# A change to a kernel

A Trainium2 kernel in Tile. Each change is traced through the code before it is run; then its result is given, and at the end why.

## The inputs

From the reference program:

~~~python
D_MODEL = 1024
BATCH = 1
SEQ = 1024
DEPTH = 1
CHUNK = 64
Q_BLOCK = 128
MLA_HEADS = 8
QK_NOPE_DIM = 64
QK_ROPE_DIM = 32
V_HEAD_DIM = 64
Q_LORA_RANK = 256
KV_LORA_RANK = 128
ATTN_WIDTH = MLA_HEADS * V_HEAD_DIM
CONV_WIDTH = D_MODEL - ATTN_WIDTH
CONV_GROUPS = 8
SHORT_CONV_K = 3
D_FF = 2816
FFN_CONV_K = 3
ROPE_THETA = 10000.0
RMS_EPS = 1e-6
LN_EPS = 1e-5
DEEPNORM_ALPHA = (2.0 * DEPTH) ** 0.25
DEEPNORM_BETA = (8.0 * DEPTH) ** -0.25
IN_PROJ_WIDTH = Q_LORA_RANK + KV_LORA_RANK + QK_ROPE_DIM + 3 * CONV_WIDTH
kernel_name = 'hybrid_mla_shortconv_convffn_block'
_first_inputs = setup_inputs
~~~

The reference program's inputs, by name, type and shape:

~~~text
x: float32 [1, 1024, 1024]
c: float32 [1, 1024]
positions: int32 [1, 1024]
w_ada: float32 [1, 1024, 6144]
b_ada: float32 [1, 6144]
w_in: float32 [1, 1024, 1952]
q_norm_g: float32 [1, 256]
w_q_up: float32 [1, 256, 768]
kv_norm_g: float32 [1, 128]
w_kv_up: float32 [1, 128, 1024]
conv_w: float32 [1, 3, 512]
conv_b: float32 [1, 512]
out_norm_g: float32 [1, 1024]
w_out: float32 [1, 1024, 1024]
ln1_g: float32 [1, 1024]
ln1_b: float32 [1, 1024]
w_up: float32 [1, 1024, 5632]
ffn_conv_w: float32 [1, 3, 5632]
ffn_conv_b: float32 [1, 5632]
w_down: float32 [1, 2816, 1024]
ln2_g: float32 [1, 1024]
ln2_b: float32 [1, 1024]
~~~

## The kernel

This version passes the check below.

~~~python
from contextlib import ExitStack
import numpy as np
import concourse.bass as bass
import concourse.tile as tile
from concourse import mybir
from concourse._compat import with_exitstack
from concourse.masks import make_identity
F32 = mybir.dt.float32
F32R = mybir.dt.float32r
AF = mybir.ActivationFunctionType
ALU = mybir.AluOpType
PSUM = bass.MemoryType.PSUM
P = 128
S = 1024
D = 1024
KD = D // P
NT = S // P
H = 8
FF = 2816
NFF = FF // P
RMS_EPS = 1e-6
LN_EPS = 1e-5
ALPHA = 2.0 ** 0.25
QK_SCALE = 96.0 ** -0.5
MAGIC = 1.5 * 2.0 ** 23
C_C = 0
C_BM = 8
C_BF = 24
C_QG = C_BF + 32
C_KVG = C_QG + 2
C_OG = C_KVG + 1
C_CW = C_OG + 8
C_CB = C_CW + 12
C_FW = C_CB + 4
C_FB = C_FW + 3 * 2 * NFF
C_N = C_FB + 2 * NFF
R_G1, R_B1, R_G2, R_B2 = range(4)
def two_pi_parts():
    from math import floor
    num = 62831853071795864769252867665590057683943387987502
    den = 10 ** 49
    scaled = (num << 120) // den
    def part(v, bits):
        sh = max(v.bit_length() - bits, 0)
        return (v >> sh) << sh
    a = part(scaled, 12)
    b = part(scaled - a, 12)
    c = part(scaled - a - b, 24)
    f = lambda v: float(v) / float(1 << 120)
    return f(a), f(b), f(c)
@with_exitstack
def block_kernel(ctx: ExitStack, tc: tile.TileContext, a: dict, out: bass.AP, dbg=None):
    nc = tc.nc
    V, A, G, T, SP = nc.vector, nc.scalar, nc.gpsimd, nc.tensor, nc.sync
    dbg = dbg or {}
    def dump(name, t):
        if name in dbg:
            SP.dma_start(out=dbg[name], in_=t)
    f = lambda t: t.bitcast(F32)
    def pool_(name, bufs=1, side="left", **kw):
        p = tc.tile_pool(name=name, bufs=bufs, side=side, reuse_waits="tile", **kw)
        return p, p.__enter__()
    def close(*ps):
        for p in ps:
            p.__exit__(None, None, None)
    def psum(name):
        p = tc.tile_pool(name=name, bufs=1, space=PSUM, reuse_waits="tile")
        return p, p.__enter__()
    cp, const = pool_("const")
    cols = const.tile([P, C_N], F32, name="cols")
    SP.dma_start(out=cols, in_=a["cols"])
    kcol = const.tile([P, 2], F32, name="kcol")
    ident = const.tile([P, P], F32, name="ident")
    make_identity(nc, ident)
    ones = const.tile([P, P], F32R, name="ones")
    bd = const.tile([P, P], F32R, name="bd")
    V.memset(f(ones), 1.0)
    V.memset(f(bd), 0.0)
    V.memset(f(bd[0:64, 0:64]), 1.0)
    V.memset(f(bd[64:128, 64:128]), 1.0)
    ones1 = const.tile([P, 1], F32, name="ones1")
    V.memset(ones1, 1.0)
    mhalf = const.tile([P, 1], F32, name="mhalf")
    V.memset(mhalf, -0.5)
    rms_eps = const.tile([P, 1], F32, name="rms_eps")
    V.memset(rms_eps, RMS_EPS)
    halfpi = const.tile([P, 1], F32, name="halfpi")
    V.memset(halfpi, float(np.float32(np.pi / 2)))
    modm = const.tile([P, KD, 2], F32, name="modm")
    modr = const.tile([P, 4, KD], F32, name="modr")
    cact = const.tile([P, KD], F32, name="cact")
    def col(i):
        return cols[:, i:i + 1]
    def flat(t):
        return t.rearrange("p a b -> p (a b)")
    def split(src, h, l, he=A, le=G):
        if he is A:
            A.copy(h, src)
        else:
            he.tensor_copy(h, src)
        le.tensor_tensor(l, src, f(h), op=ALU.subtract)
    def ln_stats(pool, src, tag):
        st = pool.tile([P, 2, 6], F32, tag=tag + "st", name=tag + "st", bufs=2)
        for i in range(2):
            V.bn_stats(out=st[:, i, :], in_=src[:, i * 512:(i + 1) * 512])
        mv = pool.tile([P, 2], F32, tag=tag + "mv", name=tag + "mv", bufs=4)
        V.bn_aggr(out=mv, in_=st)
        rs = pool.tile([P, 1], F32, tag=tag + "rs", name=tag + "rs", bufs=4)
        G.tensor_scalar(out=rs, in0=mv[:, 1:2], scalar1=1.0, scalar2=LN_EPS, op0=ALU.mult, op1=ALU.add)
        G.tensor_tensor(rs, rs, mhalf, op=ALU.pow)
        return mv[:, 0:1], rs
    def ln_apply_act(pool, out_, src, mu, rs, tag):
        nb = pool.tile([P, 1], F32, tag=tag + "nb", name=tag + "nb", bufs=4)
        V.scalar_tensor_tensor(out=nb, in0=mu, scalar=-1.0, in1=rs, op0=ALU.mult, op1=ALU.mult)
        A.activation(out=out_, in_=src, func=AF.Identity, scale=rs, bias=nb)
    def lnexp_table():
        tc.keep_in_program_order(A.preload_act_table_set("natural_log_exp_and_others"))
    def rms_apply(pool, name, tiles, gcols, onesm, n, pstile, sq_pool=False):
        W = 512
        sq = []
        for i, t in enumerate(tiles):
            q32 = pool.tile([P, W], F32, tag="t0", name=f"{name}q{i}", bufs=2)
            if sq_pool:
                G.tensor_tensor(q32, t, t, op=ALU.mult)
            else:
                A.activation(out=q32, in_=t, func=AF.Square)
            qh = pool.tile([P, W], F32R, tag="qh", name=f"{name}qh{i}", bufs=1)
            ql = pool.tile([P, W], F32R, tag="ql", name=f"{name}ql{i}", bufs=1)
            split(q32, qh, ql, he=V)
            sq.append((qh, ql))
            ps = pstile(name + "p") if i == 0 else ps
            for j, q in enumerate((qh, ql)):
                T.matmul(out=ps, lhsT=onesm, rhs=q, start=i == 0 and j == 0, stop=i == len(tiles) - 1 and j == 1)
        r0 = pool.tile([P, W], F32, tag="t1", name=name + "r", bufs=1)
        A.activation(out=r0, in_=ps, func=AF.Ln, scale=1.0 / n, bias=rms_eps)
        A.activation(out=r0, in_=r0, func=AF.Exp, scale=-0.5)
        u = pool.tile([P, W], F32, tag="t0", name=name + "u", bufs=2)
        if sq_pool:
            G.tensor_tensor(u, r0, r0, op=ALU.mult)
        else:
            A.activation(out=u, in_=r0, func=AF.Square)
        V.scalar_tensor_tensor(out=u, in0=ps, scalar=n * RMS_EPS, in1=u, op0=ALU.add, op1=ALU.mult)
        G.tensor_scalar(out=u, in0=u, scalar1=-0.5 / n, scalar2=1.5, op0=ALU.mult, op1=ALU.add)
        G.tensor_tensor(r0, r0, u, op=ALU.mult)
        for t, g in zip(tiles, gcols):
            V.scalar_tensor_tensor(out=t, in0=t, scalar=g, in1=r0, op0=ALU.mult, op1=ALU.mult)
    yp, ypool = pool_("yp", side="right")
    y = ypool.tile([P, KD, S], F32, name="y")
    psA, big = psum("psA")
    hp, hpool = pool_("hp")
    hT = [[hpool.tile([P, KD, 512], F32R, name=f"hT{nm}{hf}") for nm in "hl"] for hf in range(2)]
    wp, wpool = pool_("wp", bufs=2)
    xp, xpool = pool_("xp", side="right")
    def bigtile(name, bufs=3):
        return big.tile([P, 2, 512], F32, tag="big", name=name, bufs=bufs)
    def tptile(name, bufs=2):
        return big.tile([P, 512], F32, tag="tp", name=name, bufs=bufs)
    def load_w(src, shape, name):
        n = int(np.prod(shape))
        raw = wpool.tile([P, 1024], F32, tag="wraw", name="r" + name, bufs=2)[:, 0:n]
        h = wpool.tile([P, 1024], F32R, tag="wh", name="h" + name)[:, 0:n]
        l = wpool.tile([P, 1024], F32R, tag="wl", name="l" + name)[:, 0:n]
        v = lambda t: t.rearrange("p (k c) -> p k c", k=shape[0])
        SP.dma_start(out=v(raw), in_=src)
        split(raw, h, l)
        return v(h), v(l)
    def load_x(t):
        xt = xpool.tile([P, D], F32, name=f"xn{t}")
        SP.dma_start(out=xt, in_=a["x"][t * P:(t + 1) * P, :])
        return xt
    def load_ada(j):
        t = xpool.tile([P, KD, 256], F32, tag="ada", name=f"ada{j}", bufs=3)
        SP.dma_start(out=t, in_=a["ada_m"][j])
        return t
    xn = [load_x(t) for t in range(4)]
    ada = [load_ada(0)]
    wq3 = [load_w(a["w_in_a"][t], (KD, P), f"wi{t}") for t in range(3)]
    xn += [load_x(t) for t in range(4, NT)]
    for j in range(1, KD):
        ada.append(load_ada(j))
    SP.dma_start(out=kcol, in_=a["kcol"])
    A.activation(out=cact, in_=cols[:, C_C:C_C + KD], func=AF.Silu)
    def norm_x(t):
        mu, rs = ln_stats(xpool, xn[t], "lna")
        ln_apply_act(xpool, xn[t], xn[t], mu, rs, "lna")
    def mod_col(j):
        acc = xpool.tile([P, 256], F32, tag="macc", name=f"macc{j}", bufs=2)
        V.tensor_scalar(out=acc, in0=ada[j][:, 0, :], scalar1=cact[:, 0:1], scalar2=None, op0=ALU.mult)
        for kt in range(1, KD):
            V.scalar_tensor_tensor(out=acc, in0=ada[j][:, kt, :], scalar=cact[:, kt:kt + 1], in1=acc,
                                   op0=ALU.mult, op1=ALU.add)
        mp = tptile(f"mp{j}")
        for i in range(2):
            T.matmul(out=mp[:, i:i + 1], lhsT=acc[:, i * P:(i + 1) * P], rhs=ones1, start=True, stop=True)
        V.tensor_scalar(out=modm[:, j, 0:1], in0=mp[:, 0:1], scalar1=col(C_BM + 2 * j), scalar2=1.0,
                        op0=ALU.add, op1=ALU.add)
        V.tensor_scalar(out=modm[:, j, 1:2], in0=mp[:, 1:2], scalar1=col(C_BM + 2 * j + 1), scalar2=None,
                        op0=ALU.add)
    def make_h(j, hf):
        hf32 = xpool.tile([P, 512], F32, tag="hf32", name=f"hf32_{j}{hf}", bufs=4)
        tp = tptile(f"tpa{j}{hf}")
        for q in range(4):
            T.transpose(tp[:, q * P:(q + 1) * P], xn[4 * hf + q][:, j * P:(j + 1) * P], ident)
        A.activation(out=hf32, in_=tp, func=AF.Identity, scale=modm[:, j, 0:1], bias=modm[:, j, 1:2])
        split(hf32, hT[hf][0][:, j, :], hT[hf][1][:, j, :])
    def mm3_w(ps, k, wh, wl, first, last, n_out=P, halves=(0, 1)):
        for i, (w, m) in enumerate(((wh, 0), (wh, 1), (wl, 0))):
            for hf in halves:
                T.matmul(out=ps[0:n_out, hf, :], lhsT=w[:, k, :], rhs=hT[hf][m][:, k, :],
                         start=first and i == 0, stop=last and i == 2)
    ps3 = [bigtile(f"pa{t}") for t in range(3)]
    mod_col(0)
    for t in range(4):
        norm_x(t)
    make_h(0, 0)
    for t in range(3):
        mm3_w(ps3[t], 0, *wq3[t], True, False, halves=(0,))
    for t in range(4, NT):
        norm_x(t)
    for j in range(KD):
        if j:
            mod_col(j)
            make_h(j, 0)
        make_h(j, 1)
        for t in range(3):
            mm3_w(ps3[t], j, *wq3[t], j == 0, j == KD - 1, halves=(1,) if j == 0 else (0, 1))
    dump("modm", modm)
    close(xp)
    pr, prpool = pool_("pr", side="right")
    cq_h = prpool.tile([P, 2, S], F32R, name="cq_h")
    cq_l = prpool.tile([P, 2, S], F32R, name="cq_l")
    ckv_h = prpool.tile([P, S], F32R, name="ckv_h")
    ckv_l = prpool.tile([P, S], F32R, name="ckv_l")
    cosT = prpool.tile([P, S], F32, name="cosT")
    sinT = prpool.tile([P, S], F32, name="sinT")
    kb = [[prpool.tile([104, S], F32R, name=f"kb{b}{nm}") for nm in "hl"] for b in range(3)]
    wsp, wspool = pool_("wsp", bufs=2, side="right")
    tmpA, ta = pool_("tmpA")
    def wsmall(src, k, name):
        raw = wspool.tile([P, 256], F32, tag="wsr", name=name + "r")[:, 0:k * P]
        h = wspool.tile([P, 256], F32R, tag="wsh", name=name + "h")[:, 0:k * P]
        l = wspool.tile([P, 256], F32R, tag="wsl", name=name + "l")[:, 0:k * P]
        v = lambda t: t.rearrange("p (k c) -> p k c", k=k)
        SP.dma_start(out=v(raw), in_=src)
        split(raw, h, l)
        return v(h), v(l)
    lnexp_table()
    qg = const.tile([P, 2], F32, name="qg")
    V.tensor_scalar(out=qg, in0=cols[:, C_QG:C_QG + 2], scalar1=QK_SCALE, scalar2=None, op0=ALU.mult)
    cq = []
    for t in range(3):
        c32 = y[:, t, :]
        A.copy(c32, flat(ps3[t]))
        cq.append(c32)
    for hf in range(2):
        sl = slice(hf * 512, (hf + 1) * 512)
        rms_apply(ta, f"rq{hf}", [cq[0][:, sl], cq[1][:, sl]], [qg[:, 0:1], qg[:, 1:2]], ones, 256, tptile)
        for t in range(2):
            split(cq[t][:, sl], cq_h[:, t, sl], cq_l[:, t, sl], le=V if t else G)
        rms_apply(ta, f"rk{hf}", [cq[2][:, sl]], [col(C_KVG)], ones, 128, tptile)
        split(cq[2][:, sl], ckv_h[:, sl], ckv_l[:, sl])
    dump("cq0", cq[0])
    dump("ckv", cq[2])
    pa, pb, pc = two_pi_parts()
    inv2pi = 1.0 / (2.0 * np.pi)
    posi = ta.tile([P, S], mybir.dt.int32, tag="gc", name="posi")
    SP.dma_start(out=posi, in_=a["pos"].partition_broadcast(P))
    ang = cosT
    V.tensor_copy(ang, posi)
    V.tensor_scalar(out=ang, in0=ang, scalar1=kcol[:, 0:1], scalar2=None, op0=ALU.mult)
    n1 = y[:, 3, :]
    n2 = sinT
    def rnd(o, src, s):
        V.tensor_scalar(out=o, in0=src, scalar1=s, scalar2=MAGIC, op0=ALU.mult, op1=ALU.add)
        V.tensor_scalar(out=o, in0=o, scalar1=-MAGIC, scalar2=None, op0=ALU.add)
    def sub(n, c):
        V.scalar_tensor_tensor(out=ang, in0=n, scalar=-c, in1=ang, op0=ALU.mult, op1=ALU.add)
    rnd(n1, ang, inv2pi / 1024.0)
    sub(n1, pa * 1024.0)
    sub(n1, pb * 1024.0)
    rnd(n2, ang, inv2pi)
    sub(n2, pa)
    sub(n2, pb)
    sub(n1, pc * 1024.0)
    sub(n2, pc)
    PI = float(np.float32(np.nextafter(np.float32(np.pi), np.float32(0))))
    V.tensor_scalar(out=ang, in0=ang, scalar1=-PI, scalar2=PI, op0=ALU.max, op1=ALU.min)
    V.scalar_tensor_tensor(out=n1, in0=ang, scalar=-1.0, in1=ang, op0=ALU.mult, op1=ALU.max)
    A.activation(out=sinT, in_=ang, func=AF.Sin, scale=kcol[:, 1:2])
    A.activation(out=cosT, in_=n1, func=AF.Sin, scale=-1.0, bias=halfpi)
    lnexp_table()
    dump("cosT", cosT)
    dump("sinT", sinT)
    def rope(pool, raw, n, name):
        for hf in range(2):
            sl = slice(hf * 512, (hf + 1) * 512)
            sw = pool.tile([P, 512], F32, tag="t0", name=name + "sw", bufs=2)
            for j in range(n // 32):
                for i in range(2):
                    SP.dma_start(out=sw[32 * j + 16 * i:32 * j + 16 * i + 16, :],
                                 in_=raw[32 * j + 16 - 16 * i:32 * j + 32 - 16 * i, sl])
            V.tensor_tensor(raw[0:n, sl], raw[0:n, sl], cosT[0:n, sl], op=ALU.mult)
            G.tensor_tensor(sw[0:n], sw[0:n], sinT[0:n, sl], op=ALU.mult)
            V.tensor_tensor(raw[0:n, sl], raw[0:n, sl], sw[0:n], op=ALU.add)
    psr = bigtile("psr")
    wr = load_w(a["w_in_r"], (KD, 32), "wir")
    for k in range(KD):
        mm3_w(psr, k, *wr, k == 0, k == KD - 1, n_out=32)
    kr = y[0:32, 3, :]
    A.copy(kr, flat(psr[0:32]))
    rope(ta, kr, 32, "kr")
    dump("kr", kr)
    kr_h = prpool.tile([P, S], F32R, tag="qrh", name="kr_h")
    kr_l = prpool.tile([P, S], F32R, tag="qrl", name="kr_l")
    split(kr, kr_h[0:32], kr_l[0:32])
    for b in range(3):
        for t, src in zip(kb[b], (kr_h, kr_l)):
            SP.dma_start(out=f(t[64:96, :]), in_=f(src[0:32]))
    def up(ps, w, rh, rl, nk):
        for k in range(nk):
            for i, (wt, m) in enumerate(((w[0], rh), (w[0], rl), (w[1], rh))):
                for hf in range(2):
                    T.matmul(out=ps[:, hf, :], lhsT=wt[:, k, :], rhs=m(k)[:, hf * 512:(hf + 1) * 512],
                             start=k == 0 and i == 0, stop=k == nk - 1 and i == 2)
    cqh, cql = (lambda k: cq_h[:, k, :]), (lambda k: cq_l[:, k, :])
    ckh, ckl = (lambda k: ckv_h), (lambda k: ckv_l)
    def rope_q(g, ps, qr, pool):
        up(ps, wsmall(a["wq_r"][g], 2, f"wqr{g}"), cqh, cql, 2)
        A.copy(qr, flat(ps))
        rope(pool, qr, P, f"qr{g}")
        qr_h = prpool.tile([P, S], F32R, tag="qrh", name=f"qrh{g}")
        qr_l = prpool.tile([P, S], F32R, tag="qrl", name=f"qrl{g}")
        split(qr, qr_h, qr_l)
        return qr_h, qr_l
    def nope_pair(nm, p_, ps):
        w, nk, m = (a["wq_n"], 2, (cqh, cql)) if nm == "q" else (a["wk"], 1, (ckh, ckl))
        up(ps, wsmall(w[p_], nk, f"w{nm}{p_}"), m[0], m[1], nk)
        ph = prpool.tile([P, S], F32R, tag="pairh", name=f"ph{nm}{p_}")
        pl = prpool.tile([P, S], F32R, tag="pairl", name=f"pl{nm}{p_}")
        A.copy(ph, flat(ps))
        V.tensor_tensor(pl, flat(ps), f(ph), op=ALU.subtract)
        return ph, pl
    def k_pair(p_, ps):
        pair = nope_pair("k", p_, ps)
        for hh in range(2):
            for d, s_ in zip(kb[(2 * p_ + hh) % 3], pair):
                SP.dma_start(out=f(d[0:64, :]), in_=f(s_[64 * hh:64 * hh + 64, :]))
    def q_pair(p_, ps):
        return nope_pair("q", p_, ps)
    def q_buffers(p_, pair, qr):
        for hh in range(2):
            dst = qb[(2 * p_ + hh) % 3]
            r = 32 * (2 * (p_ % 2) + hh)
            n = slice(64 * hh, 64 * hh + 64)
            for i in range(2):
                SP.dma_start(out=f(dst[i][0:64, :]), in_=f(pair[i][n, :]))
                SP.dma_start(out=f(dst[i][64:96, :]), in_=f(qr[i][r:r + 32, :]))
    def ada_rest(v):
        acc = y[:, 0, :]
        for kt in range(KD):
            raw = y[:, 1 + kt % 2, :]
            SP.dma_start(out=raw, in_=a["ada_r"][v, kt])
            s = cact[:, kt:kt + 1]
            if kt == 0:
                V.tensor_scalar(out=acc, in0=raw, scalar1=s, scalar2=None, op0=ALU.mult)
            else:
                V.scalar_tensor_tensor(out=acc, in0=raw, scalar=s, in1=acc, op0=ALU.mult, op1=ALU.add)
        mp = tptile(f"mpf{v}")
        for j in range(KD):
            T.matmul(out=mp[:, j:j + 1], lhsT=acc[:, j * P:(j + 1) * P], rhs=ones1, start=True, stop=True)
        b = C_BF + KD * v
        V.tensor_tensor(modr[:, v, :], mp[:, 0:KD], cols[:, b:b + KD], op=ALU.add)
        if v == 1:
            V.tensor_scalar(out=modr[:, 1, :], in0=modr[:, 1, :], scalar1=1.0, scalar2=None, op0=ALU.add)
    def conv_taps(i, u, gc, hf):
        lo, hi = hf * 512, (hf + 1) * 512
        w = lambda k: col(C_CW + 3 * i + k)
        A.activation(out=u[:, lo:hi], in_=gc[:, lo:hi], func=AF.Identity, scale=w(2), bias=col(C_CB + i))
        for d in (1, 2):
            o = max(lo, d)
            V.scalar_tensor_tensor(out=u[:, o:hi], in0=gc[:, o - d:hi - d], scalar=w(2 - d), in1=u[:, o:hi],
                                   op0=ALU.mult, op1=ALU.add)
    for i in range(4):
        wc, pc_ = [], []
        gc = ta.tile([P, S], F32, tag="gc", name=f"gc{i}")
        u = ta.tile([P, S], F32, tag="cu", name=f"cu{i}")
        steps = ([(0, (0, 1)), (1, (0, 1)), (2, (0, 1))] if i < 3 else
                 [(0, (0, 1)), (1, (0,)), (2, (0,)), (1, (1,)), (2, (1,))])
        for part, halves in steps:
            if len(wc) == part:
                wc.append(load_w(a["w_conv"][i, part], (KD, P), f"wc{i}{part}"))
                pc_.append(bigtile(f"psc{i}{part}"))
            ps = pc_[part]
            for k in range(KD):
                mm3_w(ps, k, *wc[part], k == 0, k == KD - 1, halves=halves)
            for hf in halves:
                sl = slice(hf * 512, (hf + 1) * 512)
                if part == 0:
                    A.copy(gc[:, sl], ps[:, hf, :])
                elif part == 1:
                    V.tensor_tensor(gc[:, sl], ps[:, hf, :], gc[:, sl], op=ALU.mult)
                    conv_taps(i, u, gc, hf)
                else:
                    yk = y[:, 4 + i, sl]
                    V.tensor_tensor(yk, ps[:, hf, :], u[:, sl], op=ALU.mult)
                    rms_apply(ta, f"ry{i}{hf}", [yk], [col(C_OG + 4 + i)], bd, 64, tptile)
        if i < 2:
            ada_rest(2 * i)
            ada_rest(2 * i + 1)
        if i == 1:
            SP.dma_start(out=y[0:24, 1, :], in_=a["masks"])
            for b in range(3):
                SP.dma_start(out=f(kb[b][0][96:104, :]), in_=y[8:16, 1, :])
                SP.dma_start(out=f(kb[b][1][96:104, :]), in_=y[16:24, 1, :])
        if i == 1:
            qr = rope_q(0, bigtile("psqr0"), y[:, 3, :], ta)
        elif i == 2:
            k_pair(0, bigtile("psk0"))
            pair = q_pair(0, bigtile("psq0"))
    dump("yconv", y[:, 4:8, :])
    dump("modr", modr)
    close(tmpA, wp, hp, psA)
    psB, big = psum("psB")
    b1p, b1 = pool_("b1")
    qb = [[b1.tile([104, S], F32R, name=f"qb{b}{nm}") for nm in "hl"] for b in range(3)]
    wvr = b1.tile([P, 512], F32, tag="t0", name="wvr", bufs=2)
    wvh = b1.tile([P, 512], F32R, tag="qh", name="wvh")
    wvl = b1.tile([P, 512], F32R, tag="ql", name="wvl")
    SP.dma_start(out=wvr, in_=a["wv"])
    split(wvr, wvh, wvl)
    vt = b1.tile([P, NT, H, 2, 64], F32R, name="vt")
    b2p, b2 = pool_("b2")
    q_buffers(0, pair, qr)
    for b in range(3):
        SP.dma_start(out=f(qb[b][0][96:104, :]), in_=y[0:8, 1, :])
        SP.dma_start(out=f(qb[b][1][96:104, :]), in_=y[16:24, 1, :])
    stile = lambda name: big.tile([P, 2, 512], F32, tag="s", name=name, bufs=2)
    tp3 = lambda name: tptile(name, bufs=3)
    def v_up():
        for t in range(NT):
            pst = tp3(f"psv{t}")
            sl = slice(t * P, (t + 1) * P)
            for i, (l, r) in enumerate(((ckv_h, wvh), (ckv_h, wvl), (ckv_l, wvh))):
                T.matmul(out=pst, lhsT=l[:, sl], rhs=r, start=i == 0, stop=i == 2)
            pv = pst.rearrange("p (h c) -> p h c", h=H)
            A.copy(vt[:, t, :, 0, :], pv)
            V.tensor_tensor(vt[:, t, :, 1, :], pv, f(vt[:, t, :, 0, :]), op=ALU.subtract)
    def scores(h, half):
        qh_, ql_ = qb[h % 3]
        kh_, kl_ = kb[h % 3]
        pts = []
        for q4 in range(4):
            qt = 4 * half + q4
            n = P * (qt + 1)
            qs = slice(qt * P, (qt + 1) * P)
            st = flat(stile(f"s{h}{qt}"))
            for i, (l, r) in enumerate(((qh_, kh_), (qh_, kl_), (ql_, kh_))):
                for c0 in range(0, n, 512):
                    c1 = min(n, c0 + 512)
                    T.matmul(out=st[:, c0:c1], lhsT=l[:, qs], rhs=r[:, c0:c1], start=i == 0, stop=i == 2)
            mx = b2.tile([P, 1], F32, tag="mx", name=f"mx{h}{qt}", bufs=8)
            V.tensor_reduce(out=mx, in_=st[:, 0:n], op=ALU.max, axis=mybir.AxisListType.X, negate=True)
            pt = b2.tile([P, 512 * (half + 1)], F32, tag=f"p{half}", name=f"p{h}{qt}", bufs=4)
            sm = b2.tile([P, 1], F32, tag="sm", name=f"sm{h}{qt}", bufs=8)
            A.activation(out=pt[:, 0:n], in_=st[:, 0:n], func=AF.Exp, bias=mx, accum_out=sm)
            ri = b2.tile([P, 1], F32, tag="ri", name=f"ri{h}{qt}", bufs=8)
            V.reciprocal(ri, sm)
            G.tensor_scalar(out=pt[:, 0:n], in0=pt[:, 0:n], scalar1=ri, scalar2=1.0, op0=ALU.mult, op1=ALU.mult)
            pts.append(pt)
        return pts
    def weighted(h, half, pts):
        o = big.tile([P, 512], F32, tag="o", name=f"o{h}{half}")
        nk = 4 * half + 4
        for kt in range(nk):
            q0 = max(0, kt - 4 * half)
            c0 = q0 * P
            tp = tp3(f"tp{h}{half}{kt}")
            for q4 in range(q0, 4):
                T.transpose(tp[:, q4 * P:(q4 + 1) * P], pts[q4][:, kt * P:(kt + 1) * P], ident)
            pth = b2.tile([P, 512], F32R, tag="pth", name=f"pth{h}{half}{kt}", bufs=3)
            ptl = b2.tile([P, 512], F32R, tag="ptl", name=f"ptl{h}{half}{kt}", bufs=3)
            A.copy(pth[:, c0:], tp[:, c0:])
            V.tensor_tensor(ptl[:, c0:], tp[:, c0:], f(pth[:, c0:]), op=ALU.subtract)
            T.matmul(out=o[:, c0:], lhsT=flat(vt[:, kt, h]), rhs=pth[:, c0:],
                     start=kt == 0, stop=True, skip_group_check=True)
            T.matmul(out=o[0:64, c0:], lhsT=vt[:, kt, h, 0, :], rhs=ptl[:, c0:],
                     start=False, stop=True, skip_group_check=True)
        r0 = 64 * (h % 2)
        ysl = y[r0:r0 + 64, h // 2, half * 512:(half + 1) * 512]
        A.copy(ysl, o[64:128, :])
        V.tensor_tensor(ysl, o[0:64, :], ysl, op=ALU.add)
    v_up()
    for p_ in range(4):
        for hh in range(2):
            h = 2 * p_ + hh
            for half in range(2):
                pts = scores(h, half)
                weighted(h, half, pts)
            if hh == 0 and p_ < 3:
                if p_ == 1:
                    qr = rope_q(1, stile("psqr1"), b2.tile([P, S], F32, name="qr1"), b1)
                k_pair(p_ + 1, stile(f"psk{p_ + 1}"))
                q_buffers(p_ + 1, q_pair(p_ + 1, stile(f"psq{p_ + 1}")), qr)
        for hf in range(2):
            rms_apply(b1, f"rya{p_}{hf}", [y[:, p_, hf * 512:(hf + 1) * 512]], [col(C_OG + p_)], bd, 64, tp3, sq_pool=p_ < 3)
    dump("y", y)
    close(b2p, b1p, psB, wsp, pr)
    psC, big = psum("psC")
    rp, rpool = pool_("rp")
    ra = [rpool.tile([P, D], F32, name=f"ra{t}") for t in range(NT)]
    wup, wupool = pool_("wup", bufs=2)
    wop, wopool = pool_("wop", side="right")
    tmpC, tc_ = pool_("tmpC", bufs=2)
    wo = []
    for k in [4, 5, 6, 7, 0, 1, 2, 3]:
        raw = wopool.tile([P, D], F32, tag="wor", name=f"wor{k}", bufs=2)
        h = wopool.tile([P, D], F32R, name=f"woh{k}")
        l = wopool.tile([P, D], F32R, name=f"wol{k}")
        SP.dma_start(out=raw, in_=a["w_out"][k])
        split(raw, h, l, le=V if k % 2 else G)
        wo.append((k, h, l))
    def gate_row(dst, v, name):
        for hf in range(2):
            tp = tptile(f"{name}{hf}")
            for q in range(4):
                T.matmul(out=tp[:, q * P:(q + 1) * P], lhsT=modr[:, v, 4 * hf + q:4 * hf + q + 1].to_broadcast([P, P]),
                         rhs=ident, start=True, stop=True)
            A.copy(dst[:, hf * 512:(hf + 1) * 512], tp)
    gate_m = tc_.tile([P, D], F32, name="gate_m", bufs=1)
    gate_row(gate_m, 0, "gm")
    g1 = tc_.tile([P, D], F32, name="g1", bufs=1)
    b1_ = tc_.tile([P, D], F32, name="b1", bufs=1)
    SP.dma_start(out=g1, in_=a["rows"][R_G1].partition_broadcast(P))
    SP.dma_start(out=b1_, in_=a["rows"][R_B1].partition_broadcast(P))
    def load_up(ci):
        raw = wupool.tile([P, 1024], F32, tag="wraw", name=f"ur{ci}")
        wh = wupool.tile([P, KD, P], F32R, tag="wh", name=f"uh{ci}")
        wl = wupool.tile([P, KD, P], F32R, tag="wl", name=f"ul{ci}")
        SP.dma_start(out=raw, in_=a["w_up"][ci])
        split(raw, flat(wh), flat(wl))
        return wh, wl
    for t in range(NT):
        sl = slice(t * P, (t + 1) * P)
        xt = tc_.tile([P, D], F32, tag="x", name=f"xr{t}")
        SP.dma_start(out=xt, in_=a["x"][sl, :])
        ps = bigtile(f"pso{t}")
        for part in (1, 0):
            yh = tc_.tile([P, 4, P], F32R, tag=f"yh{part}", name=f"yh{t}{part}")
            yl = tc_.tile([P, 4, P], F32R, tag=f"yl{part}", name=f"yl{t}{part}")
            split(y[:, 4 * part:4 * part + 4, sl], yh, yl)
            for i, (k, wh, wl) in enumerate(wo[4 * (1 - part):4 * (1 - part) + 4]):
                for n, (l, r) in enumerate(((yh, wh), (yh, wl), (yl, wh))):
                    for hf in range(2):
                        T.matmul(out=ps[:, hf, :], lhsT=l[:, k % 4, :], rhs=r[:, hf * 512:(hf + 1) * 512],
                                 start=part == 1 and i == 0 and n == 0, stop=part == 0 and i == 3 and n == 2)
        r = tc_.tile([P, D], F32, tag="r", name=f"r{t}")
        V.tensor_tensor(r, flat(ps), gate_m, op=ALU.mult)
        V.scalar_tensor_tensor(out=r, in0=xt, scalar=ALPHA, in1=r, op0=ALU.mult, op1=ALU.add)
        mu, rs = ln_stats(tc_, r, "lnc")
        V.tensor_scalar(out=r, in0=r, scalar1=mu, scalar2=rs, op0=ALU.subtract, op1=ALU.mult)
        G.tensor_tensor(r, r, g1, op=ALU.mult)
        V.tensor_tensor(r, r, b1_, op=ALU.add)
        A.mul(ra[t], r, ALPHA)
        mu, rs = ln_stats(tc_, r, "lnd")
        V.tensor_scalar(out=r, in0=r, scalar1=mu, scalar2=rs, op0=ALU.subtract, op1=ALU.mult)
        for hf in range(2):
            tp = tptile(f"tpc{t}{hf}")
            for q in range(4):
                k = 4 * hf + q
                T.transpose(tp[:, q * P:(q + 1) * P], r[:, k * P:(k + 1) * P], ident)
            A.copy(y[:, 4 * hf:4 * hf + 4, sl], tp.rearrange("p (k c) -> p k c", k=4))
    for t in range(NT):
        if f"ra{t}" in dbg:
            dump(f"ra{t}", ra[t])
    ups = [load_up(0), load_up(NFF)]
    close(tmpC, wop, psC)
    psD, big = psum("psD")
    h2p, h2pool = pool_("h2p", side="right")
    h2 = [[h2pool.tile([P, KD, 512], F32R, name=f"h2{nm}{hf}") for nm in "hl"] for hf in range(2)]
    for hf in range(2):
        for k in range(KD):
            ysl = y[:, k, hf * 512:(hf + 1) * 512]
            V.tensor_scalar(out=ysl, in0=ysl, scalar1=modr[:, 1, k:k + 1], scalar2=modr[:, 2, k:k + 1],
                            op0=ALU.mult, op1=ALU.add)
            split(ysl, h2[hf][0][:, k, :], h2[hf][1][:, k, :], le=V)
    dump("h2", y)
    fp, fpool = pool_("fp", bufs=4)
    def ring(first, n):
        st = [0]
        def nxt():
            st[0] += 1
            return y[:, first + (st[0] - 1) % n, :]
        return nxt
    gate_f, g2, b2_ = y[:, 0, :], y[:, 1, :], y[:, 2, :]
    ug_buf, uv_buf, dr_buf = ring(3, 2), ring(5, 1), ring(6, 2)
    def ff_up(ci, w, u, halves_first):
        wh, wl = w
        ps = big.tile([P, 2, 512], F32, tag="big", name=f"pu{ci}", bufs=4)
        for hfs in (((0,), (1,)) if halves_first else ((0, 1),)):
            for k in range(KD):
                for n, (w_, m) in enumerate(((wh, 0), (wh, 1), (wl, 0))):
                    for hf in hfs:
                        T.matmul(out=ps[:, hf, :], lhsT=w_[:, k, :], rhs=h2[hf][m][:, k, :],
                                 start=k == 0 and n == 0, stop=k == KD - 1 and n == 2)
        ps = flat(ps)
        w = lambda k: col(C_FW + 3 * ci + k)
        A.activation(out=u, in_=ps, func=AF.Identity, scale=w(2), bias=col(C_FB + ci))
        V.scalar_tensor_tensor(out=u[:, 1:S], in0=ps[:, 0:S - 1], scalar=w(1), in1=u[:, 1:S],
                               op0=ALU.mult, op1=ALU.add)
        V.scalar_tensor_tensor(out=u[:, 2:S], in0=ps[:, 0:S - 2], scalar=w(0), in1=u[:, 2:S],
                               op0=ALU.mult, op1=ALU.add)
        return u
    groups = []
    i0 = 0
    for n in (2, 4, 4, 4, 4, 4):
        groups.append(list(range(i0, i0 + n)))
        i0 += n
    assert i0 == NFF
    def final(t, r):
        mu, rs = ln_stats(fpool, r, "lne")
        V.tensor_scalar(out=r, in0=r, scalar1=mu, scalar2=rs, op0=ALU.subtract, op1=ALU.mult)
        G.tensor_tensor(r, r, g2, op=ALU.mult)
        V.tensor_tensor(r, r, b2_, op=ALU.add)
        SP.dma_start(out=out[t * P:(t + 1) * P, :], in_=r)
    for gi, grp in enumerate(groups):
        last = gi == len(groups) - 1
        acts, wds = [], []
        if last:
            SP.dma_start(out=g2, in_=a["rows"][R_G2].partition_broadcast(P))
            SP.dma_start(out=b2_, in_=a["rows"][R_B2].partition_broadcast(P))
        for i in grp:
            us = []
            for part in range(2):
                ci = part * NFF + i
                w = ups[part] if i == 0 else load_up(ci)
                us.append(ff_up(ci, w, (ug_buf if part == 0 else uv_buf)(), i < 2))
            ug, uv = us
            A.activation(out=ug, in_=ug, func=AF.Silu)
            V.tensor_tensor(ug, ug, uv, op=ALU.mult)
            ah = fpool.tile([P, S], F32R, tag="ah", name=f"ah{i}")
            al = fpool.tile([P, S], F32R, tag="al", name=f"al{i}")
            split(ug, ah, al)
            if f"act{i}" in dbg:
                dump(f"act{i}", ug)
            acts.append((ah, al))
            if i == 0:
                psg = big.tile([P, 2, 512], F32, tag="big", name="gf", bufs=4)
                for k in range(KD):
                    T.matmul(out=flat(psg)[:, k * P:(k + 1) * P], lhsT=modr[:, 3, k:k + 1].to_broadcast([P, P]),
                             rhs=ident, start=True, stop=True)
                A.copy(gate_f, flat(psg))
            raw = dr_buf()
            dh = fpool.tile([P, D], F32R, tag="dh", name=f"dh{i}")
            dl = fpool.tile([P, D], F32R, tag="dl", name=f"dl{i}")
            SP.dma_start(out=raw, in_=a["w_down"][i])
            G.tensor_tensor(raw, raw, gate_f, op=ALU.mult)
            split(raw, dh, dl)
            wds.append((dh, dl))
        n = len(grp)
        for t in range(NT):
            sl = slice(t * P, (t + 1) * P)
            ps = big.tile([P, 2, 512], F32, tag="big", name=f"pd{gi}{t}", bufs=4)
            for k in range(n):
                for m, (l, r) in enumerate(((acts[k][0], wds[k][0]), (acts[k][0], wds[k][1]), (acts[k][1], wds[k][0]))):
                    for hf in range(2):
                        T.matmul(out=ps[:, hf, :], lhsT=l[:, sl], rhs=r[:, hf * 512:(hf + 1) * 512],
                                 start=k == 0 and m == 0, stop=k == n - 1 and m == 2)
            V.tensor_tensor(ra[t], flat(ps), ra[t], op=ALU.add)
            if last:
                final(t, ra[t])
    close(fp, h2p, wup, rp, psD, yp, cp)
def prepare(inputs):
    g = {k: np.asarray(v) for k, v in inputs.items()}
    ca = np.ascontiguousarray
    o = {}
    o["x"] = ca(g["x"][0])
    o["pos"] = ca(g["positions"][0].astype(np.int32, copy=False))
    w_ada = g["w_ada"][0].reshape(KD, P, 6, KD, P)
    m = np.stack([w_ada[:, :, 1], w_ada[:, :, 0]], axis=3)
    o["ada_m"] = ca(m.transpose(2, 1, 0, 3, 4).reshape(KD, P, KD, 2 * P))
    o["ada_r"] = ca(w_ada.reshape(KD, P, 6, D)[:, :, [2, 4, 3, 5]].transpose(2, 0, 1, 3))
    b = g["b_ada"][0].reshape(6, KD, P)
    w_in = g["w_in"][0].reshape(KD, P, -1)
    tile_ = lambda c0, n: w_in[:, :, c0:c0 + n].transpose(1, 0, 2)
    o["w_in_a"] = ca(np.stack([tile_(P * t, P) for t in range(3)]))
    o["w_in_r"] = ca(tile_(384, 32))
    o["w_conv"] = ca(np.stack([np.stack([tile_(c0 + P * i, P) for c0 in (928, 1440, 416)]) for i in range(4)]))
    wq = g["w_q_up"][0].reshape(2, P, H, 96)
    o["wq_n"] = ca(wq[..., :64].reshape(2, P, 4, P).transpose(2, 1, 0, 3))
    o["wq_r"] = ca(wq[..., 64:].reshape(2, P, 2, P).transpose(2, 1, 0, 3))
    wkv = g["w_kv_up"][0].reshape(P, H, P)
    o["wk"] = ca(wkv[..., :64].reshape(P, 4, 1, P).transpose(1, 0, 2, 3))
    o["wv"] = ca(wkv[..., 64:].reshape(P, 512))
    o["w_out"] = ca(g["w_out"][0].reshape(KD, P, D))
    o["w_up"] = ca(g["w_up"][0].reshape(KD, P, 2 * NFF, P).transpose(2, 1, 0, 3).reshape(2 * NFF, P, KD * P))
    o["w_down"] = ca(g["w_down"][0].reshape(NFF, P, D))
    cols = [
        g["c"][0].reshape(KD, P).T,
        np.stack([b[1], b[0]], axis=1).reshape(2 * KD, P).T,
        b[2].T, b[4].T, b[3].T, b[5].T,
        g["q_norm_g"][0].reshape(2, P).T,
        g["kv_norm_g"][0].reshape(1, P).T,
        g["out_norm_g"][0].reshape(KD, P).T,
        g["conv_w"][0].reshape(3, 4, P).transpose(2, 1, 0).reshape(P, 12),
        g["conv_b"][0].reshape(4, P).T,
        g["ffn_conv_w"][0].reshape(3, 2 * NFF, P).transpose(2, 1, 0).reshape(P, 6 * NFF),
        g["ffn_conv_b"][0].reshape(2 * NFF, P).T,
    ]
    o["cols"] = ca(np.concatenate(cols, axis=1))
    assert o["cols"].shape == (P, C_N)
    o["rows"] = ca(np.stack([g["ln1_g"][0], g["ln1_b"][0], g["ln2_g"][0], g["ln2_b"][0]]))
    inv = np.float32(10000.0) ** (-np.arange(0, 32, 2, dtype=np.float32) / np.float32(32))
    kc = np.zeros((P, 2), np.float32)
    kc[:, 0] = np.tile(inv, P // 16)
    kc[:, 1] = np.tile(np.repeat(np.array([-1.0, 1.0], np.float32), 16), P // 32)
    o["kcol"] = kc
    blk = np.arange(S) // P
    odd = (np.arange(S) // 64) % 2
    mk = np.zeros((3 * KD, S), np.float32)
    for r in range(KD):
        mk[r, (blk == r) & (odd == 0)] = 1.0
        mk[KD + r, (blk == r) & (odd == 1)] = -2.0 ** 100
    o["masks"] = mk
    return o
def kernel(**inputs):
    import concourse.bacc as bacc
    from concourse.bass_utils import run_bass_kernel_spmd
    nc = bacc.Bacc("TRN2", target_bir_lowering=False, num_devices=1, dynamic_dma_scratch_size=1024)
    arrays = prepare(inputs)
    aps = {k: nc.dram_tensor(k + "_in", v.shape, mybir.dt.from_np(v.dtype), kind="ExternalInput").ap()
           for k, v in arrays.items()}
    out = nc.dram_tensor("out_x", (S, D), F32, kind="ExternalOutput").ap()
    with tile.TileContext(nc, schedule_with_timeline_sim=True) as tc:
        block_kernel(tc, aps, out)
    res = run_bass_kernel_spmd(nc, [{k + "_in": v for k, v in arrays.items()}], core_ids=[0])
    return res.results[0]["out_x"].reshape(1, S, D)
~~~

## The check

Each version is built for the chip and then run in the instruction-level simulator with its race detector on. The run must end, and the outputs must be finite and agree with the reference within bounds. A version can fail by a data race, a semaphore race, a deadlock, NaN or inf, wrong values, a read of memory that it has not written, or a refusal by the build. The simulator fills memory that was never written with NaN and refuses most reads of bytes that still belong to an earlier tile. Tile gives a tile its slot at its first write; tiles of one tag take their slots in the order in which the code first writes them, while other ready work may be reordered; a deadlock over slots is found when the kernel is built.

## Change 1, to the kernel above

~~~diff
--- before.py
+++ after.py
@@ -151,10 +151,12 @@
     hT = [[hpool.tile([P, KD, 512], F32R, name=f"hT{nm}{hf}") for nm in "hl"] for hf in range(2)]
     wp, wpool = pool_("wp", bufs=2)
     xp, xpool = pool_("xp", side="right")
-    def bigtile(name, bufs=3):
-        return big.tile([P, 2, 512], F32, tag="big", name=name, bufs=bufs)
-    def tptile(name, bufs=2):
-        return big.tile([P, 512], F32, tag="tp", name=name, bufs=bufs)
+    def bigtile(name):
+        return big.tile([P, 2, 512], F32, tag="big", name=name, bufs=2)
+    def tptile(name):
+        return big.tile([P, 512], F32, tag="tp", name=name, bufs=4)
+    def halftiles(name):
+        return [tptile(name + "a"), tptile(name + "b")]
     def load_w(src, shape, name):
         n = int(np.prod(shape))
         raw = wpool.tile([P, 1024], F32, tag="wraw", name="r" + name, bufs=2)[:, 0:n]
@@ -206,9 +208,11 @@
     def mm3_w(ps, k, wh, wl, first, last, n_out=P, halves=(0, 1)):
         for i, (w, m) in enumerate(((wh, 0), (wh, 1), (wl, 0))):
             for hf in halves:
-                T.matmul(out=ps[0:n_out, hf, :], lhsT=w[:, k, :], rhs=hT[hf][m][:, k, :],
+                T.matmul(out=ps[hf][0:n_out, :], lhsT=w[:, k, :], rhs=hT[hf][m][:, k, :],
                          start=first and i == 0, stop=last and i == 2)
-    ps3 = [bigtile(f"pa{t}") for t in range(3)]
+    def halves_of(ps):
+        return [ps[:, 0, :], ps[:, 1, :]]
+    ps3 = [halves_of(bigtile("pa0")), halves_of(bigtile("pa1")), halftiles("pa2")]
     mod_col(0)
     for t in range(4):
         norm_x(t)
@@ -250,7 +254,8 @@
     cq = []
     for t in range(3):
         c32 = y[:, t, :]
-        A.copy(c32, flat(ps3[t]))
+        for hf in range(2):
+            A.copy(c32[:, hf * 512:(hf + 1) * 512], ps3[t][hf])
         cq.append(c32)
     for hf in range(2):
         sl = slice(hf * 512, (hf + 1) * 512)
@@ -305,7 +310,7 @@
     psr = bigtile("psr")
     wr = load_w(a["w_in_r"], (KD, 32), "wir")
     for k in range(KD):
-        mm3_w(psr, k, *wr, k == 0, k == KD - 1, n_out=32)
+        mm3_w(halves_of(psr), k, *wr, k == 0, k == KD - 1, n_out=32)
     kr = y[0:32, 3, :]
     A.copy(kr, flat(psr[0:32]))
     rope(ta, kr, 32, "kr")
@@ -392,7 +397,7 @@
                 pc_.append(bigtile(f"psc{i}{part}"))
             ps = pc_[part]
             for k in range(KD):
-                mm3_w(ps, k, *wc[part], k == 0, k == KD - 1, halves=halves)
+                mm3_w(halves_of(ps), k, *wc[part], k == 0, k == KD - 1, halves=halves)
             for hf in halves:
                 sl = slice(hf * 512, (hf + 1) * 512)
                 if part == 0:
@@ -419,8 +424,7 @@
             pair = q_pair(0, bigtile("psq0"))
     dump("yconv", y[:, 4:8, :])
     dump("modr", modr)
-    close(tmpA, wp, hp, psA)
-    psB, big = psum("psB")
+    close(tmpA, wp, hp)
     b1p, b1 = pool_("b1")
     qb = [[b1.tile([104, S], F32R, name=f"qb{b}{nm}") for nm in "hl"] for b in range(3)]
     wvr = b1.tile([P, 512], F32, tag="t0", name="wvr", bufs=2)
@@ -434,8 +438,8 @@
     for b in range(3):
         SP.dma_start(out=f(qb[b][0][96:104, :]), in_=y[0:8, 1, :])
         SP.dma_start(out=f(qb[b][1][96:104, :]), in_=y[16:24, 1, :])
-    stile = lambda name: big.tile([P, 2, 512], F32, tag="s", name=name, bufs=2)
-    tp3 = lambda name: tptile(name, bufs=3)
+    stile = bigtile
+    tp3 = tptile
     def v_up():
         for t in range(NT):
             pst = tp3(f"psv{t}")
@@ -469,7 +473,7 @@
             pts.append(pt)
         return pts
     def weighted(h, half, pts):
-        o = big.tile([P, 512], F32, tag="o", name=f"o{h}{half}")
+        o = tptile(f"o{h}{half}")
         nk = 4 * half + 4
         for kt in range(nk):
             q0 = max(0, kt - 4 * half)
@@ -504,8 +508,7 @@
         for hf in range(2):
             rms_apply(b1, f"rya{p_}{hf}", [y[:, p_, hf * 512:(hf + 1) * 512]], [col(C_OG + p_)], bd, 64, tp3, sq_pool=p_ < 3)
     dump("y", y)
-    close(b2p, b1p, psB, wsp, pr)
-    psC, big = psum("psC")
+    close(b2p, b1p, wsp, pr)
     rp, rpool = pool_("rp")
     ra = [rpool.tile([P, D], F32, name=f"ra{t}") for t in range(NT)]
     wup, wupool = pool_("wup", bufs=2)
@@ -573,8 +576,7 @@
         if f"ra{t}" in dbg:
             dump(f"ra{t}", ra[t])
     ups = [load_up(0), load_up(NFF)]
-    close(tmpC, wop, psC)
-    psD, big = psum("psD")
+    close(tmpC, wop)
     h2p, h2pool = pool_("h2p", side="right")
     h2 = [[h2pool.tile([P, KD, 512], F32R, name=f"h2{nm}{hf}") for nm in "hl"] for hf in range(2)]
     for hf in range(2):
@@ -595,7 +597,7 @@
     ug_buf, uv_buf, dr_buf = ring(3, 2), ring(5, 1), ring(6, 2)
     def ff_up(ci, w, u, halves_first):
         wh, wl = w
-        ps = big.tile([P, 2, 512], F32, tag="big", name=f"pu{ci}", bufs=4)
+        ps = bigtile(f"pu{ci}")
         for hfs in (((0,), (1,)) if halves_first else ((0, 1),)):
             for k in range(KD):
                 for n, (w_, m) in enumerate(((wh, 0), (wh, 1), (wl, 0))):
@@ -644,7 +646,7 @@
                 dump(f"act{i}", ug)
             acts.append((ah, al))
             if i == 0:
-                psg = big.tile([P, 2, 512], F32, tag="big", name="gf", bufs=4)
+                psg = bigtile("gf")
                 for k in range(KD):
                     T.matmul(out=flat(psg)[:, k * P:(k + 1) * P], lhsT=modr[:, 3, k:k + 1].to_broadcast([P, P]),
                              rhs=ident, start=True, stop=True)
@@ -659,16 +661,18 @@
         n = len(grp)
         for t in range(NT):
             sl = slice(t * P, (t + 1) * P)
-            ps = big.tile([P, 2, 512], F32, tag="big", name=f"pd{gi}{t}", bufs=4)
+            ps = halftiles(f"pd{gi}{t}")
             for k in range(n):
                 for m, (l, r) in enumerate(((acts[k][0], wds[k][0]), (acts[k][0], wds[k][1]), (acts[k][1], wds[k][0]))):
                     for hf in range(2):
-                        T.matmul(out=ps[:, hf, :], lhsT=l[:, sl], rhs=r[:, hf * 512:(hf + 1) * 512],
+                        T.matmul(out=ps[hf], lhsT=l[:, sl], rhs=r[:, hf * 512:(hf + 1) * 512],
                                  start=k == 0 and m == 0, stop=k == n - 1 and m == 2)
-            V.tensor_tensor(ra[t], flat(ps), ra[t], op=ALU.add)
+            for hf in range(2):
+                rs_ = ra[t][:, hf * 512:(hf + 1) * 512]
+                V.tensor_tensor(rs_, ps[hf], rs_, op=ALU.add)
             if last:
                 final(t, ra[t])
-    close(fp, h2p, wup, rp, psD, yp, cp)
+    close(fp, h2p, wup, rp, psA, yp, cp)
 def prepare(inputs):
     g = {k: np.asarray(v) for k, v in inputs.items()}
     ca = np.ascontiguousarray
~~~

### Trace

1. The hunks, in the diff's order.
 - `bigtile` goes from 3 slots to 2, `tptile` from 2 to 4; `halftiles` takes two `tp` tiles.
 - `mm3_w` writes `ps[hf][0:n_out, :]`; `halves_of` gives two views; `ps3[2]` becomes `halftiles("pa2")`, moving from tag `big` to tag `tp`.
 - The copies of `ps3` into `y` become one per half.
 - `psr` and the conv tiles pass through `halves_of`.
 - `psB`, `psC`, `psD` disappear; `psA` lives to the end; `stile`, `tp3` alias `bigtile`, `tptile`; `o` moves to tag `tp`.
 - `pu`, `gf` use `bigtile` (4 slots before, 2 now); `pd` uses `halftiles`, with its add split per half.

2. PSUM space. A `big` tile is 2 x 512 x 4 = 4096 bytes, two banks; a `tp` tile is 2048 bytes, one bank. 2 x 2 + 4 x 1 = 8 banks, exactly the eight that the Trainium skill's PSUM page gives. Every matmul still writes 512 columns of one bank at most. Space closes.

3. Shapes. `ps[hf][0:n_out, :]` on a view `ps[:, 0, :]` is [n_out, 512], as before; on a `tp` tile it is the same shape. `flat(psr[0:32])` still applies to the unsplit tile. `A.copy(c32[:, hf * 512:(hf + 1) * 512], ps3[t][hf])` is [128, 512] on both sides. Legal.

4. Order of first writes in tag `tp` during the opening phase. `mod_col(0)` writes `mp0`. `make_h(0, 0)` writes `tpa00`. Then `mm3_w(ps3[t], 0, *wq3[t], True, False, halves=(0,))` with t = 2 writes `pa2a`. Then, in the j loop at j = 0, `make_h(j, 1)` writes `tpa01`, and the t = 2 matmul with `halves=(1,)` writes `pa2b`. At j = 1 follow `mp1`, `tpa10`, `tpa11`, and so on to `tpa71`. By count alone: `mp0`, `tpa00`, `pa2a`, `tpa01` fill the four slots, `pa2b` takes the slot that `mp0` leaves, and two slots remain for the other tiles. Slot numbers are enough.

5. Question: can `pa2a` be written at its place in that order? Its first writer reads `wq3[2]`, that is `hwi2`. `load_w` takes `h = wpool.tile([P, 1024], F32R, tag="wh", name="h" + name)` with no `bufs`, so the pool's `wp, wpool = pool_("wp", bufs=2)` holds. `wq3` makes three tiles of tag `wh`: `hwi0`, `hwi1`, `hwi2`. Two slots serve three tiles. `hwi2` is first written by `split(raw, h, l)` and needs `hwi0` or `hwi1` released. The same holds for `wl`.

6. When is `hwi0` released? After its last reader: `mm3_w(ps3[t], j, *wq3[t], j == 0, j == KD - 1, ...)` with t = 0, j = 7. That matmul reads `hT[0][m][:, 7, :]` and `hT[1][m][:, 7, :]`. These are written by `make_h(7, 0)` and `make_h(7, 1)`, out of `tpa70` and `tpa71`, both of tag `tp`. `hwi1` has the same condition with t = 1.

7. How did the version before get through this? There `pa0`, `pa1`, `pa2` were the three slots of tag `big`, and `mp`/`tpa` were alone in `tp`. The t = 2 matmuls were not ready, but t = 0 and t = 1 could run ahead through j = 7, since ready work may be reordered; every `tpa` tile could be written without `pa2`. Then `hwi0` was released, `hwi2` was split, and t = 2 ran last. The two weight slots were thus just sufficient.

8. Now the same in the changed version. `tpa01` comes after `pa2a` in tag `tp`, and tiles of one tag are first written in code order. So `tpa01` waits for `pa2a`; `pa2a` waits for `hwi2`; `hwi2` waits for the release of `hwi0` or `hwi1`; that release waits for the t = 0 or t = 1 matmuls at j = 7; those wait for `hT` at k = 7; that waits for `tpa70` and `tpa71`; and these stand behind `pa2a` (and `pa2b`) in the same tag. The chain returns to its start.

9. Does any free slot break the cycle? At that point `mp0` and `tpa00` are read and gone, so `tp` has free slots; but the hold is the order of first writes, not the count. Even `tpa01`, needed for j = 0 half 1, stays behind `pa2a`. Could `hwi2` reach a slot otherwise? `wp` is unchanged in the diff, and `hwi0` is used at every j. `wraw` with 2 slots is no help: `raw` is released after its own split, so the third load gets in, but the split's targets `h` and `l` do not. Nothing opens the cycle.

10. The remaining places, briefly. Conv with i = 3: `psc30` is read out before `psc32` is written, so `psc31` and `psc32` hold the two `big` slots. Attention: `tp{h}{half}0` is written first, then `o`, which leaves three slots for transposes and no wait on a later `tp` tile. In `ff_up`, each `pu` is drained by the activation and two vector ops before the second next one; `gf` comes after both `pu` tiles of i = 0. The `pd` pair uses two of four `tp` slots, drained by the per-half adds. These places close.

11. The two halves of `V.tensor_tensor(rs_, ps[hf], rs_, op=ALU.add)` write disjoint columns of `ra[t]`, with a single PSUM input, and `final(t, ra[t])` reads both afterwards, tracked by Tile. No wrong value is visible there.

12. Weighing: the circular wait of step 8 is independent of timing, follows from two weight slots for three held weights plus the shared `tp` order, and is met in the first phase. No other fault was found. The forecast is that the build will stop with a deadlock over slots.

Verdict before the run: it deadlocks (chance of passing: 4 in 100).

### Result

The version deadlocked.

~~~text
DeadlockException: Deadlock detected!
Tile rwc00_879 (needed by I-882, InstDMACopy from kernel.py::166) is waiting for a slot of tag 'wraw' of pool 'wp' (bufs=2); all of that tag's slots are held by rwi2_125, rwir_800.
Tile wq1r_2281 (needed by I-2284, InstDMACopy from kernel.py::248) is waiting for a slot of tag 'wsr' of pool 'wsp' (bufs=2); all of that tag's slots are held by wk1r_2260, wq0r_1704.
Tile macc3_397 (needed by I-398, InstTensorScalarPtr from kernel.py::190) is waiting for a slot of tag 'macc' of pool 'xp' (bufs=2); all of that tag's slots are held by macc1_297, macc2_347.
Tile ada6_149 (needed by I-150, InstDMACopy from kernel.py::175) is waiting for a slot of tag 'ada' of pool 'xp' (bufs=3); all of that tag's slots are held by ada3_143, ada4_145, ada5_147.
Tile hwi2_126 (needed by I-129, InstTensorCopy from kernel.py::98) is waiting for a slot of tag 'wh' of pool 'wp' (bufs=2); all of that tag's slots are held by hwi0_114, hwi1_120.
Tile wq0h_1705 (needed by I-1708, InstTensorCopy from kernel.py::98) is waiting for a slot of tag 'wsh' of pool 'wsp' (bufs=2); all of that tag's slots are held by wk0h_1684, wqr0h_1421.
If the tiles on a line above must be live at the same time, raise bufs= for their tag or give some of them another tag.
  line 737, in kernel: with tile.TileContext(nc, schedule_with_timeline_sim=True) as tc:
~~~

## Trying a fix

Steps 5 to 8 found this fault: `hwi2_126` waits while `hwi0_114` and `hwi1_120` hold tag `wh`; `macc3_397` waits behind `macc1_297` and `macc2_347`. Writing `pa2` after `tpa71` cures it; a third weight slot would need SBUF throughout the life of `wp`.

~~~diff
--- before.py
+++ after.py
@@ -218,5 +218,5 @@
         norm_x(t)
     make_h(0, 0)
-    for t in range(3):
+    for t in range(2):
         mm3_w(ps3[t], 0, *wq3[t], True, False, halves=(0,))
     for t in range(4, NT):
@@ -227,6 +227,8 @@
             make_h(j, 0)
         make_h(j, 1)
-        for t in range(3):
+        for t in range(2):
             mm3_w(ps3[t], j, *wq3[t], j == 0, j == KD - 1, halves=(1,) if j == 0 else (0, 1))
+    for j in range(KD):
+        mm3_w(ps3[2], j, *wq3[2], j == 0, j == KD - 1)
     dump("modm", modm)
     close(xp)
~~~

All `mp` and `tpa` tiles now precede `pa2a` and `pa2b` in tag `tp`, so the first two accumulations finish and free `hwi0` and `hwi1` for `hwi2`. Both halves still start at j = 0 and stop at j = 7. No space is added. The later sharing of `tp` by `o` and the transposes, never reached before, is the remaining risk; its live counts stay within four, so passing is likely. Chance of passing: 88 in 100.

The patched version passed the check.

The patch cures the fault, though it was not run on a chip: the pass confirms that `hwi2` gets its slot once one of the first two accumulations has ended. It adds no order that the two `wh` slots did not already force, and gives up neither an overlap nor a part of the change. Slots for the third weight outside `wp` would be another place to mend. The two edits were not tested singly.

## Why change 1 failed

The rule that decides the case comes from the check's text: tiles of one tag are first written in the order in which the code writes them, whatever slots are free. Before the change, `pa2` stood in tag `big` with three slots, and no `mp` or `tpa` tile came behind it, so the late split of its weight held up nothing that the split itself waited for.

On a chip. The build stops while the instructions are being ordered, so no program exists and nothing reaches a chip.

The trace in hindsight. The forecast was right. Step 8 decided it, resting on steps 5 and 6, which hold. The 8 banks of step 2 recount, and with `pa2a` and `pa2b` held, 4 - 2 leaves 2 slots.

Step 9's point that `tp` is held by order and not by count fits the message, in which no printed line waits for a `tp` slot. Its remark that the third load gets a `wraw` slot is borne out by `rwi2_125` holding one. The later places of step 10 stand unchanged in the patched version, which passed, so none of them deadlocks in that build.

To carry over. When a tile is moved into another tag, check whether its first writer can run at its place in that tag's code order; an operand that waits for a slot freed only by work that needs a later tile of that tag closes a cycle, however many slots are free.
